# A change to a kernel

A Trainium2 kernel in Tile. Each change is traced through the code before it is run; then its result is given, and at the end why.

## The inputs

From the reference program:

~~~python
D_MODEL = 1024
BATCH = 1
SEQ = 256
DEPTH = 1
CONV_DIM = 1024
CONV_K = 31
HG_HEADS = 8
HG_DK = 128
HG_DV = 128
HG_CHUNK = 64
HG_KDIM = HG_HEADS * HG_DK
HG_VDIM = HG_HEADS * HG_DV
OFF_CA = 0
OFF_CB = OFF_CA + CONV_DIM
OFF_Q = OFF_CB + CONV_DIM
OFF_F = OFF_Q + HG_KDIM
OFF_I = OFF_F + HG_KDIM
OFF_G = OFF_I + HG_VDIM
OFF_GC = OFF_G + HG_VDIM
OFF_GH = OFF_GC + D_MODEL
IN_COLS = OFF_GH + D_MODEL
N_EXPERTS = 32
TOP_K = 4
D_FF = 1024
SWIGLU_ALPHA = 1.702
SWIGLU_LIMIT = 7.0
MOE_BLOCK = 256
EPS = 1e-6
N_MOD = 6
kernel_name = "hybrid_conv_hgrn2_moe_adaln_block"
_drawn_inputs = setup_inputs
def setup_inputs(seed: int = 0) -> dict:
    key = jax.random.key(seed)
    ks = jax.random.split(key, 24)
    n = jax.random.normal
    f32 = jnp.float32
    D, L = D_MODEL, DEPTH
    return {
        "x": n(ks[0], (BATCH, SEQ, D), f32),
        "c": n(ks[1], (BATCH, D), f32),
        "w_ada": n(ks[2], (L, D, N_MOD * D), f32) * (0.5 * D ** -0.5),
        "b_ada": n(ks[3], (L, N_MOD * D), f32) * 0.01,
        "g_mix": 1.0 + 0.02 * n(ks[4], (L, D), f32),
        "w_in": n(ks[5], (L, D, IN_COLS), f32) * D ** -0.5,
        "conv_dw": n(ks[6], (L, CONV_K, CONV_DIM), f32) * CONV_K ** -0.5,
        "conv_dw_bias": n(ks[7], (L, CONV_DIM), f32) * 0.01,
        "conv_ln_g": 1.0 + 0.02 * n(ks[8], (L, CONV_DIM), f32),
        "conv_ln_b": n(ks[9], (L, CONV_DIM), f32) * 0.01,
        "w_conv_out": n(ks[10], (L, CONV_DIM, D), f32) * CONV_DIM ** -0.5,
        "lb_param": n(ks[11], (L + 1, HG_KDIM), f32) * 0.5,
        "hgrn_norm_g": 1.0 + 0.02 * n(ks[12], (L, HG_DV), f32),
        "w_hgrn_out": n(ks[13], (L, HG_VDIM, D), f32) * HG_VDIM ** -0.5,
        "w_out": n(ks[14], (L, D, D), f32) * D ** -0.5,
        "g_ffn": 1.0 + 0.02 * n(ks[15], (L, D), f32),
        "w_router": n(ks[16], (L, D, N_EXPERTS), f32) * D ** -0.5,
        "b_router": n(ks[17], (L, N_EXPERTS), f32) * 0.01,
        "w1": n(ks[18], (L, N_EXPERTS, D, 2 * D_FF), f32) * D ** -0.5,
        "b1": n(ks[19], (L, N_EXPERTS, 2 * D_FF), f32) * 0.01,
        "w2": n(ks[20], (L, N_EXPERTS, D_FF, D), f32) * D_FF ** -0.5,
        "b2": n(ks[21], (L, N_EXPERTS, D), f32) * 0.01,
        "g_final": 1.0 + 0.02 * n(ks[22], (D,), f32),
    }
def setup_inputs(seed=0):
    import zlib
    import numpy as np
    out = dict(_drawn_inputs(seed))
    spreads = {}
    factors = {'b_ada': 3.66,
     'g_mix': 6.29,
     'conv_dw_bias': 64.0,
     'conv_ln_g': 64.0,
     'conv_ln_b': 200.0,
     'hgrn_norm_g': 8.0,
     'g_ffn': 14.17,
     'b_router': 42.226,
     'b1': 55.27,
     'b2': 200.0,
     'g_final': 22.481}
    for name, (base, spread) in spreads.items():
        noise = np.random.default_rng([zlib.crc32(name.encode()), seed]).standard_normal(out[name].shape)
        drawn = base * np.exp(spread * noise) if base else spread * noise
        out[name] = __import__('jax').numpy.asarray(drawn.astype(out[name].dtype))
    for name, factor in factors.items():
        out[name] = (out[name] * factor).astype(out[name].dtype)
    return out
~~~

## The kernel

This version passes the check below. Parts that the changes do not touch are left out, as marked.

~~~python
from contextlib import ExitStack, contextmanager
import numpy as np
import concourse.bass as bass
import concourse.tile as tile
from concourse import mybir
from concourse._compat import with_exitstack
F32 = mybir.dt.float32
F32R = mybir.dt.float32r
BF16 = mybir.dt.bfloat16
I32 = mybir.dt.int32
AF = mybir.ActivationFunctionType
ALU = mybir.AluOpType
PSUM = bass.MemoryType.PSUM
P = 128
T = 256
NT = T // P
D = 1024
KT = D // P
E = 32
FF = 1024
CAP = 64
CONV_K = 31
HEADS = 8
TOP_K = 4
ALPHA = 1.702
LIMIT = 7.0
EPS = 1e-6
BIG = 3e38
NSLOT = 21
N_FIRST = 3
RELOAD_AFTER = 21
X2_AT = 16
SECTIONS = (1, 2, 3, 0)
MOD_AT = [6 + (3 * i) // 2 for i in range(16)]
MOD_EXTRA = {}
LOADS = ()
TRACE = None
TAPS = [2] * 6 + [12] * 8 + [8] * 8 + [12] * 10
LN_FROM = 25
SPLIT_DVE = (0, 2, 4, 6)
E_RUN = E
PR_GMIX = 0
PR_SH1 = 8
PR_SC1 = 16
PR_DWB = 24
PR_LNG = 32
PR_LNB = 40
PR_LB = 48
PR_NG = 64
PR_C = 65
PR_GFFN = 73
PR_SH2 = 81
PR_SC2 = 89
PR_DW = 97
PR_COLS = PR_DW + KT * CONV_K
CO_ID = 0
CO_TRI = 128
CO_IOTA = 256
CO_MASK = 384
N_MASK = 6
CO_SEL4 = CO_MASK + N_MASK * 32
CO_SELB = CO_SEL4 + 1
CO_LIM = CO_SELB + 3
CO_COLS = CO_LIM + E
EARLY_AT = (1, 2, 4, 5)
N_EARLY = len(EARLY_AT)
IN_ORDER = (
    [b for i in range(4) for b in (i, 4 + i)]
    + [8, 9, 12, 13, 10, 11, 14, 15]
    + [16, 17, 18, 19]
    + [20, 21, 22, 23]
    + [24, 25, 26, 27, 28, 29, 30, 31]
)
@with_exitstack
def block_kernel(ctx, tc, xT_d, x_d, prm_d, con_d, wada0_d, wada_d, bada_d, gfin_d, win_d, wco_d, who_d, wo_d,
                 wr_d, br_d, w1_d, b12_d, w2_d, out_d, dbg=None):
    nc = tc.nc
    dbg = dbg or {}
    fix = ctx.enter_context(tc.tile_pool(name="fix", bufs=1))
    big = ctx.enter_context(tc.tile_pool(name="big", bufs=NSLOT))
    med = ctx.enter_context(tc.tile_pool(name="med", bufs=10))
    sml = ctx.enter_context(tc.tile_pool(name="sml", bufs=1))
    psp = ctx.enter_context(tc.tile_pool(name="psp", bufs=8, space=PSUM))
    def dump(name, ap):
        if name in dbg:
            nc.gpsimd.dma_start(out=dbg[name], in_=ap)
    live = [0]
    pending = []
    loaded = {}
    plan = iter(LOADS)
    spare = None
    def note(*what):
        if TRACE is not None:
            TRACE.append(what)
    def take_slot(shape, name, dt):
        live[0] += 1
        assert live[0] <= NSLOT, name
        return big.tile(shape, dt, tag="s", name=name)
    def slot(shape, name, dt=F32):
        note("slot", name)
        return take_slot(shape, name, dt)
    def queue(key, shape, src, into=None):
        note("queue", key, into is None)
        pending.append((key, shape, src, into))
    def load():
        key, shape, src, into = pending.pop(0)
        t = into if into is not None else take_slot(shape, "w_" + "_".join(map(str, key)), src.dtype)
        nc.sync.dma_start(out=t, in_=src)
        loaded[key] = t
    def pump():
        note("pump")
        if spare is None:
            for _ in range(next(plan, 0)):
                load()
        else:
            while pending and live[0] < NSLOT - spare:
                load()
    def fetch(key):
        note("fetch", key)
        while key not in loaded:
            load()
        return loaded.pop(key)
    def free(n=1):
        note("free", n)
        live[0] -= n
        pump()
    def queue_blocks(nm, src, blocks):
        for b in blocks:
            queue((nm, b), [P, KT, 256], src[b])
    reused = {}
    def temp(name, dt=F32):
        return reused[name] if reused else med.tile([P, 512], dt, tag="t", name=name)
    def bank(name):
        return reused[name] if reused else psp.tile([P, 512], F32, tag="ps", name=name)
    br = fix.tile([32, E], F32, name="br")
    wr = med.tile([P, KT, E], F32, tag="owt", bufs=3, name="wr")
    bada = temp("bada")[:32, :]
    b12 = fix.tile([96, 3, FF], BF16, name="b12")
    hots = fix.tile([96, E], BF16, name="hots")
    def ada_chunks():
        for j in SECTIONS:
            for k2 in range(4):
                yield ("ada", j, k2), [P, 2, D], wada_d[k2 * 2 * P:(k2 + 1) * 2 * P, j * D:(j + 1) * D].rearrange(
                    "(k p) n -> p k n", p=P)
    chunks = ada_chunks()
    for kt in range(KT):
        queue(("ada0", kt), [P, KT, 256], wada0_d[kt])
        queue_blocks("in", win_d, [IN_ORDER[n] for n in range(N_EARLY) if EARLY_AT[n] == kt])
    for n in range(N_EARLY, len(IN_ORDER)):
        queue_blocks("in", win_d, IN_ORDER[n:n + 1])
        if n == MOD_AT[0]:
            queue(("bada",), None, bada_d, bada)
        if n in MOD_AT:
            queue(*next(chunks))
    queue(("b12",), [96, FF], b12_d)
    queue(("wr",), None, wr_d, wr)
    queue(("br",), None, br_d, br)
    queue_blocks("ho", who_d, range(4))
    queue_blocks("co", wco_d, range(4))
    queue(("x",), [P, NT, D], x_d.rearrange("(t p) d -> p t d", p=P))
    queue_blocks("wo", wo_d, range(4))
    for e in range(E_RUN):
        for kt in range(KT):
            queue(("w1", e, kt), [P, 2 * FF], w1_d[e, kt * P:(kt + 1) * P, :])
        for k2 in range(4):
            queue(("w2", e, k2), [P, 2, D], w2_d[e, k2 * 2 * P:(k2 + 1) * 2 * P, :].rearrange("(k p) d -> p k d", p=P))
    queue(("gfin",), [P, D], gfin_d.partition_broadcast(P))
    xT = slot([P, KT, T], "xT")
    nc.sync.dma_start(out=xT, in_=xT_d.rearrange("(k p) t -> p k t", p=P))
    prm = fix.tile([P, PR_COLS], F32, name="prm")
    nc.scalar.dma_start(out=prm, in_=prm_d)
    con = fix.tile([P, CO_COLS], F32, name="con")
    nc.scalar.dma_start(out=con, in_=con_d)
    pump()
    ident = con[:, CO_ID:CO_ID + P]
    tri = fix.tile([P, P], BF16, name="tri")
    ones16 = fix.tile([P, P], BF16, name="ones16")
    iota = con[:, CO_IOTA:CO_IOTA + P]
    masks = con[:, CO_MASK:CO_SEL4].bitcast(I32).rearrange("p (m j) -> p m j", m=N_MASK)
    sel4 = con[:, CO_SEL4:CO_SEL4 + 1]
    selb = [con[:, CO_SELB + b:CO_SELB + b + 1] for b in range(2)]
    ones = fix.tile([P, P], F32, name="ones")
    nc.vector.memset(ones, 1.0)
    eps = fix.tile([P, 1], F32, name="eps")
    nc.vector.memset(eps, EPS)
    def rsqrt_mean(dst, src, n):
        nc.scalar.activation(dst, src, AF.Sqrt, bias=eps[:dst.shape[0]], scale=1.0 / n)
        nc.vector.reciprocal(out=dst, in_=dst)
    order = tc.manual_schedule(engines={mybir.EngineType.PE, mybir.EngineType.Activation, mybir.EngineType.DVE})
    order.__enter__()
    xsq = slot([P, KT, T], "xsq")
    nc.scalar.activation(xsq, xT, AF.Square)
    csig = sml.tile([P, KT], F32, name="csig")
    nc.scalar.activation(csig, prm[:, PR_C:PR_C + KT], AF.Sigmoid)
    nc.vector.tensor_tensor(out=csig, in0=csig, in1=prm[:, PR_C:PR_C + KT], op=ALU.mult)
    cact = med.tile([P, KT, 32], F32, tag="owt", bufs=3, name="cact")
    nc.vector.tensor_copy(cact, csig.unsqueeze(2).to_broadcast([P, KT, 32]))
    def column_parts(src, name):
        part = bank(name + "p")
        for i in range(2):
            for g in range(4):
                nc.tensor.matmul(part[g * 32:(g + 1) * 32, :T], lhsT=ones[:, 0:32], rhs=src[:, 2 * g + i, :],
                                 start=i == 0, stop=i == 1)
        sb = temp(name + "s")
        nc.scalar.copy(out=sb[:, :T], in_=part[:, :T])
        return sb
    def column_total(sb, name):
        full = bank(name)
        nc.tensor.matmul(full[:, :T], lhsT=sel4.to_broadcast([P, P]), rhs=sb[:, :T], start=True, stop=True)
        return full[:, :T]
    ss = column_total(column_parts(xsq, "ss"), "ss")
    free()
    rs = temp("rs")
    rsqrt_mean(rs[:, :T], ss, D)
    lbp = prm[:, PR_LB:PR_LB + 16].rearrange("p (l k) -> p l k", l=2)
    lbx = sml.tile([P, KT], F32, name="lbx")
    lbe = sml.tile([P, 2, KT], F32, name="lbe")
    lbv = fix.tile([P, 2, KT], F32, name="lbv")
    nc.vector.tensor_tensor(out=lbx, in0=lbp[:, 0, :], in1=lbp[:, 1, :], op=ALU.max)
    nc.vector.tensor_tensor(out=lbe, in0=lbp, in1=lbx.unsqueeze(1).to_broadcast([P, 2, KT]), op=ALU.subtract)
    nc.scalar.activation(lbe, lbe, AF.Exp)
    nc.vector.tensor_tensor(out=lbx, in0=lbe[:, 0, :], in1=lbe[:, 1, :], op=ALU.add)
    nc.vector.reciprocal(out=lbx, in_=lbx)
    nc.vector.tensor_tensor(out=lbv, in0=lbe, in1=lbx.unsqueeze(1).to_broadcast([P, 2, KT]), op=ALU.mult)
    sc1b = fix.tile([P, KT], F32, name="sc1b")
    nc.vector.tensor_scalar(out=sc1b, in0=prm[:, PR_SC1:PR_SC1 + KT], scalar1=1.0, scalar2=None, op0=ALU.add)
    sh1 = fix.tile([P, KT], F32, name="sh1")
    s1 = fix.tile([P, KT], F32, name="s1")
    hh = slot([P, KT, T], "hh", F32R)
    hl = slot([P, KT, T], "hl", F32R)
    def mod_first(kt):
        w = fetch(("ada0", kt))
        m = bank("mod0")
        for i in range(2):
            for g in range(4):
                nc.tensor.matmul(m[g * 32:(g + 1) * 32, :256], lhsT=cact[:, 2 * g + i, :], rhs=w[:, 2 * g + i, :],
                                 start=i == 0, stop=i == 1)
        free()
        sb = temp("mod0s")
        nc.scalar.copy(out=sb[:, :256], in_=m[:, :256])
        return sb
    def h_tile(kt, sb):
        mt = bank("mt")
        for i in range(2):
            nc.tensor.matmul(mt[:, i:i + 1], lhsT=sb[:, i * P:(i + 1) * P], rhs=sel4, start=True, stop=True)
        col = slice(kt, kt + 1)
        nc.vector.tensor_tensor(out=sh1[:, col], in0=mt[:, 0:1], in1=prm[:, PR_SH1 + kt:PR_SH1 + kt + 1], op=ALU.add)
        nc.vector.scalar_tensor_tensor(out=s1[:, col], in0=mt[:, 1:2], scalar=sc1b[:, col],
                                       in1=prm[:, PR_GMIX + kt:PR_GMIX + kt + 1], op0=ALU.add, op1=ALU.mult)
        nc.vector.scalar_tensor_tensor(out=xT[:, kt, :], in0=xT[:, kt, :], scalar=s1[:, col], in1=rs[:, :T],
                                       op0=ALU.mult, op1=ALU.mult)
        nc.scalar.activation(hh[:, kt, :], xT[:, kt, :], AF.Identity, bias=sh1[:, col])
        nc.vector.scalar_tensor_tensor(out=hl[:, kt, :], in0=xT[:, kt, :], scalar=sh1[:, col],
                                       in1=hh[:, kt, :].bitcast(F32), op0=ALU.add, op1=ALU.subtract)
    sh2 = fix.tile([P, KT], F32, name="sh2")
    g2 = fix.tile([P, KT], F32, name="g2")
    ga2 = fix.tile([P, 512], F32, name="ga2")
    ga1 = None
    def mod_section(j):
        nonlocal ga1
        m = bank(f"mod{j}")
        for k2 in range(4):
            w = fetch(("ada", j, k2))
            if k2 == 0 and j in (0, 3):
                for b in range(2):
                    nc.tensor.matmul(m[b * 32:(b + 1) * 32, :],
                                     lhsT=ident[:32, 4 + 2 * j + b:5 + 2 * j + b].to_broadcast([32, 32]),
                                     rhs=bada, start=True, stop=False)
            for h in range(2):
                for b in range(2):
                    g = 2 * h + b
                    nc.tensor.matmul(m[g * 32:(g + 1) * 32, :], lhsT=cact[:, 2 * k2 + h, :],
                                     rhs=w[:, h, b * 512:(b + 1) * 512], start=k2 == 0 and (h == 1 or j in (1, 2)), stop=k2 == 3)
            free()
            yield
        sb = temp(f"mods{j}")
        nc.scalar.copy(out=sb, in_=m)
        yield
        if j in (1, 2):
            mt = bank("mt")
            for kt in range(KT):
                nc.tensor.matmul(mt[:, kt:kt + 1], lhsT=sb[:, (kt % 4) * P:(kt % 4 + 1) * P], rhs=selb[kt // 4],
                                 start=True, stop=True)
            if j == 1:
                nc.vector.tensor_tensor(out=sh2, in0=mt[:, :KT], in1=prm[:, PR_SH2:PR_SH2 + KT], op=ALU.add)
            else:
                nc.vector.scalar_tensor_tensor(out=g2, in0=mt[:, :KT], scalar=1.0, in1=prm[:, PR_SC2:PR_SC2 + KT],
                                               op0=ALU.add, op1=ALU.add)
                nc.vector.tensor_tensor(out=g2, in0=g2, in1=prm[:, PR_GFFN:PR_GFFN + KT], op=ALU.mult)
        elif j == 0:
            ga1 = [temp("ga1") for _ in range(2)]
            for b in range(2):
                other = temp("ga1b")
                nc.gpsimd.partition_broadcast(ga1[b], sb[b * 32:b * 32 + 1, :])
                nc.gpsimd.partition_broadcast(other, sb[b * 32 + 64:b * 32 + 65, :])
                nc.vector.tensor_tensor(out=ga1[b], in0=ga1[b], in1=other, op=ALU.add)
        else:
            bb = bank("bb")
            for b in range(2):
                nc.tensor.matmul(bb[b * 64:(b + 1) * 64, :], lhsT=selb[b].to_broadcast([P, 64]), rhs=sb,
                                 start=True, stop=True)
            nc.scalar.copy(out=ga2, in_=bb)
        yield
    parts = {}
    def split_weight(key, eng):
        if key in parts:
            return
        w = fetch(key)
        wh = slot([P, KT, 256], "wh", F32R)
        wl = slot([P, KT, 256], "wl", F32R)
        for i in range(0, KT, 4):
            ks = slice(i, i + 4)
            nc.scalar.copy(out=wh[:, ks, :], in_=w[:, ks, :])
            eng.tensor_tensor(out=wl[:, ks, :], in0=w[:, ks, :], in1=wh[:, ks, :].bitcast(F32), op=ALU.subtract)
        free()
        parts[key] = wh, wl
    units = [("in", b) for b in IN_ORDER] + [(nm, b) for nm in ("ho", "co", "wo") for b in range(4)]
    def split_unit(n):
        if n < len(units):
            split_weight(units[n], nc.vector if n in SPLIT_DVE else nc.gpsimd)
    def split(src, name):
        h = slot([P, KT, T], name + "h", F32R)
        l = slot([P, KT, T], name + "l", F32R)
        for kt in range(KT):
            nc.scalar.copy(out=h[:, kt, :], in_=src[:, kt, :])
            nc.vector.tensor_tensor(out=l[:, kt, :], in0=src[:, kt, :], in1=h[:, kt, :].bitcast(F32), op=ALU.subtract)
        return h, l
    def prod_kt(out, kt, wh, wl, ah, al, cols, toks, tokens_out, first=True):
        pairs = ((wh, ah), (wh, al), (wl, ah)) if not tokens_out else ((wh, ah), (wl, ah), (wh, al))
        for i, (w, a) in enumerate(pairs):
            lt, rh = w[:, kt, cols], a[:, kt, toks]
            if tokens_out:
                lt, rh = rh, lt
            nc.tensor.matmul(out, lhsT=lt, rhs=rh, start=first and kt == 0 and i == 0, stop=kt == KT - 1 and i == 2,
                             skip_group_check=not first)
    def block_product(key, ah, al, name, tokens_out=False):
        wh, wl = parts.pop(key)
        ps = bank(name).rearrange("p (m t) -> p m t", m=2)
        for m in range(2):
            ms, full = slice(m * P, (m + 1) * P), slice(0, 256)
            for kt in range(KT):
                prod_kt(ps[:, m, :], kt, wh, wl, ah, al, full if tokens_out else ms, ms if tokens_out else full, tokens_out)
        free(2)
        return ps
    def flat(ap):
        return ap.rearrange("p a b -> p (a b)")
    def step(jobs, n):
        while n > 0 and jobs:
            try:
                next(jobs[0])
                n -= 1
            except StopIteration:
                jobs.pop(0)
    u = [None] * 4
    cv = slot([P, KT, T], "cv")
    def conv_taps(i):
        for m in range(2):
            ct = 2 * i + m
            for s in range(CONV_K):
                tap = prm[:, PR_DW + ct * CONV_K + CONV_K - 1 - s:PR_DW + ct * CONV_K + CONV_K - s]
                if s == 0:
                    nc.vector.tensor_scalar(out=cv[:, ct, :], in0=u[i][:, m, :], scalar1=tap,
                                            scalar2=prm[:, PR_DWB + ct:PR_DWB + ct + 1], op0=ALU.mult, op1=ALU.add)
                else:
                    nc.vector.scalar_tensor_tensor(out=cv[:, ct, s:], in0=u[i][:, m, :T - s], scalar=tap,
                                                   in1=cv[:, ct, s:], op0=ALU.mult, op1=ALU.add)
                yield
    q = k = f = None
    at = [None, None]
    def hgrn_half(hb):
        at[hb] = slot([P, 2048], f"at{hb}")
# ... lines 372 to 377 left out
        def level32(i):
            ps = bank("lv")[:, 0:256].rearrange("p (n t) -> p n t", t=32)
            for h in range(4):
                for j in range(2):
                    for g in range(4):
                        c = j * P + g * 32
                        nc.tensor.matmul(ps[g * 32:(g + 1) * 32, h * 2 + j, :], lhsT=kv[:, h, c:c + 32],
                                         rhs=qv[:, h, c:c + 32], start=True, stop=True)
            nc.vector.copy_predicated(a32f, masks[:, i, :].unsqueeze(1).to_broadcast([P, 8, 32]), ps)
# ... lines 387 to 447 left out
        nc.scalar.copy(out=a[:, :, 1, :], in_=ps)
# ... lines 449 to 466 left out
        nc.scalar.copy(out=sb[:, :T], in_=part[:, :T])
# ... lines 468 to 492 left out
        def square_sums(hp, osq):
            nc.tensor.matmul(oss[hp * 32:(hp + 1) * 32, :], lhsT=ones[:, 0:32], rhs=osq, start=True, stop=True)
        before = None
# ... lines 496 to 530 left out
    rbs = fix.tile([P, E], F32, name="rbs")
    def prepare():
        raw = fetch(("b12",))
        for i in range(3):
            b16 = med.tile([96, FF], BF16, tag="t", name="b16")
# ... lines 536 to 550 left out
        for kt in range(KT):
# ... lines 552 to 683 left out
        nc.scalar.copy(out=mh[:, cs, :], in_=mg[:, cs, :])
# ... lines 685 to 689 left out
    warm = sml.tile([P, 1], F32, name="warm")
    part_ss = sml.tile([P, NT, 4], F32, name="part_ss")
    lg = [bank(f"lg{t}")[:, 0:E] for t in range(NT)]
    def route_part(b):
        tp = bank("tp").rearrange("p (k t j) -> p k t j", k=2, t=NT)
        for kk in range(2):
            for t in range(NT):
                kt = 2 * b + kk
                nc.tensor.transpose(tp[:, kk, t, :], x2[:, t, kt * P:(kt + 1) * P], ident)
        x2T[b] = temp("x2T").rearrange("p (k t) -> p k t", k=2)
        nc.scalar.copy(out=x2T[b], in_=tp.rearrange("p k t j -> p k (t j)"))
    def logits_part(b):
        for t in range(NT):
            for kk in range(2):
                kt = 2 * b + kk
                nc.tensor.matmul(lg[t], lhsT=x2T[b][:, kk, t * P:(t + 1) * P], rhs=wr[:, kt, :],
                                 start=kt == 0, stop=kt == KT - 1)
# ... lines 707 to 728 left out
    r2 = sml.tile([P, NT], F32, name="r2")
    nc.vector.tensor_reduce(out=r2, in_=part_ss, axis=mybir.AxisListType.X, op=ALU.add)
    rsqrt_mean(r2, r2, D)
    def small(name, shape=(P, NT, E), dt=F32):
        return sml.tile(list(shape), dt, tag=name, name=name)
    def wide(ap, n=E):
        return ap.unsqueeze(2).to_broadcast([P, NT, n])
# ... lines 736 to 766 left out
    nc.vector.reciprocal(out=wsum, in_=wsum)
# ... lines 768 to 773 left out
    most = small("most", (P, 1))
    mosti = small("mosti", (P, 1), I32)
    nc.vector.tensor_reduce(out=most, in_=rest, axis=mybir.AxisListType.X, op=ALU.max)
    nc.vector.tensor_copy(mosti, most)
    dump("wt", wt)
    dump("pos", pos)
    acc = [[bank(f"acc{t}{g}") for g in range(2)] for t in range(NT)]
    @contextmanager
    def within():
        o, x, a, b = (temp("arm") for _ in range(4))
        p, u, v_ = (bank("arm_ps") for _ in range(3))
        reused.update(o=o, xg=x, gl=a, li=b, si=o, xg_ps=p, wt_ps=p, u_gl=u, u_lin=v_, ta=u, yp=p, ys0=a, ys1=b)
        yield
        reused.clear()
    def hot_tokens(places, weights):
        n = len(places)
        o = temp("o")[:, :2 * NT * n * CAP].rearrange("p (o t s) -> p o t s", o=2, t=NT)
        for k, by in ((0, None), (1, weights)):
            for t in range(NT):
                for i in range(n):
                    nc.vector.tensor_scalar(out=o[:, k, t, i * CAP:(i + 1) * CAP], in0=iota[:, 0:CAP],
                                            scalar1=places[i][t], scalar2=by[i][t] if by else r2[:, t:t + 1],
                                            op0=ALU.is_equal, op1=ALU.mult)
        return o
    def gather(o, owt):
        n = o.shape[3] // CAP
        xg = [None] * KT
        for h in range(n):
            ks = range(h * KT // n, (h + 1) * KT // n)
            ps = bank("xg_ps").rearrange("p (k s) -> p k s", s=n * CAP)
            sb = temp("xg").rearrange("p (k s) -> p k s", s=n * CAP)
            for i, kt in enumerate(ks):
                for t in range(NT):
                    nc.tensor.matmul(ps[:, i, :], lhsT=x2[:, t, kt * P:(kt + 1) * P], rhs=o[:, 0, t, :],
                                     start=t == 0, stop=t == NT - 1)
            for i, kt in enumerate(ks):
                nc.vector.tensor_scalar(out=sb[:, i, :], in0=ps[:, i, :], scalar1=g2[:, kt:kt + 1],
                                        scalar2=sh2[:, kt:kt + 1], op0=ALU.mult, op1=ALU.add)
                xg[kt] = sb[:, i, :]
        wt_ps = bank("wt_ps")[:n * CAP, 0:T]
        for t in range(NT):
            nc.tensor.transpose(wt_ps[:, t * P:(t + 1) * P], o[:, 1, t, :], ident)
        nc.scalar.copy(out=owt[:n * CAP, :], in_=wt_ps)
        return xg
    def first_layer(xg, i, w1s, hot):
        up = [bank("u_gl"), bank("u_lin")]
        for nb in range(2):
            for g in range(2):
                nc.tensor.matmul(up[nb][g * 64:(g + 1) * 64, :], lhsT=hot, rhs=b12[:, nb, g * 512:(g + 1) * 512],
                                 start=True, stop=False)
        for kt in range(KT):
            w = w1s(kt)
            for nb in range(2):
                for g in range(2):
                    c = nb * FF + g * 512
                    nc.tensor.matmul(up[nb][g * 64:(g + 1) * 64, :], lhsT=xg[kt][:, i * CAP:(i + 1) * CAP],
                                     rhs=w[:, c:c + 512], start=False, stop=kt == KT - 1)
        gl = temp("gl")
        li = temp("li")
        si = temp("si")
        nc.vector.tensor_scalar(out=gl, in0=up[0], scalar1=LIMIT, scalar2=None, op0=ALU.min)
        nc.scalar.activation(si, gl, AF.Sigmoid, scale=ALPHA)
        nc.vector.tensor_scalar(out=li, in0=up[1], scalar1=LIMIT, scalar2=-LIMIT, op0=ALU.min, op1=ALU.max)
        nc.vector.scalar_tensor_tensor(out=li, in0=li, scalar=1.0, in1=gl, op0=ALU.add, op1=ALU.mult)
        nc.vector.tensor_tensor(out=li, in0=li, in1=si, op=ALU.mult)
        return li
    def turn(li, at_):
        ta = bank("ta")
        for j in range(4):
            nc.tensor.transpose(ta[:, j * P:(j + 1) * P], li[:, j * P:(j + 1) * P], ident)
        nc.scalar.copy(out=at_, in_=ta)
    def second_layer(at_, w2s, hot):
        aT = at_.rearrange("p (j g s) -> p j g s", j=4, g=2)
        yp = bank("yp")
        for g in range(2):
            nc.tensor.matmul(yp[g * 64:(g + 1) * 64, :], lhsT=hot, rhs=b12[:, 2, g * 512:(g + 1) * 512],
                             start=True, stop=False)
        for k2 in range(4):
            w = w2s(k2)
            for kk in range(2):
                kt = k2 * 2 + kk
                for g in range(2):
                    nc.tensor.matmul(yp[g * 64:(g + 1) * 64, :], lhsT=aT[:, kt % 4, kt // 4, :],
                                     rhs=w[:, kk, g * 512:(g + 1) * 512], start=False, stop=kt == KT - 1)
        return yp
    def scale(yp, ys, i):
        for g in range(2):
            gs = slice(g * 64, (g + 1) * 64)
            nc.vector.tensor_tensor(out=ys[g][i * CAP:(i + 1) * CAP, :], in0=yp[gs, :], in1=ga2[gs, :], op=ALU.mult)
    def scatter(owt, ys, n, first=False, last=False):
        for t in range(NT):
            for g in range(2):
                nc.tensor.matmul(acc[t][g], lhsT=owt[:n * CAP, t * P:(t + 1) * P], rhs=ys[g][:n * CAP, :],
                                 start=first, stop=last)
    def back():
        return med.tile([P, T], F32, tag="owt", bufs=3, name="owt")
    def columns(src, e):
        return [src[:, t, e:e + 1] for t in range(NT)]
    def hot_of(e):
        return hots[:, e:e + 1].to_broadcast([96, CAP])
    def hot_pair(p):
        es = range(2 * p, 2 * p + 2)
        return hot_tokens([columns(pos, e) for e in es], [columns(wt, e) for e in es])
    def gather_pair(o):
        owt = back()
        return gather(o, owt), owt
    def shifted(src, by, nm):
        to = med.tile([P, NT], F32, tag="shifted", bufs=2, name=nm)
        nc.vector.tensor_scalar(out=to, in0=src, scalar1=-float(by), scalar2=None, op0=ALU.add)
        return [to[:, t:t + 1] for t in range(NT)]
    def reload():
        thot = small("thot", (P, E))
        tsel = sml.tile([P, NT, E], F32, tag="left", name="tsel")
        tpos = small("tpos", (P, NT))
        twt = small("twt", (P, NT))
        tcnt = small("tcnt", (P, 1))
        tcnti = small("tcnti", (P, 1), I32)
        ctr = small("ctr", (P, 1))
        thots = med.tile([96, CAP], BF16, tag="thots", bufs=1, name="thots")
        tat = temp("tat")
        def pick(dst, src):
            nc.vector.tensor_tensor(out=tsel, in0=src, in1=thot.unsqueeze(1).to_broadcast([P, NT, E]), op=ALU.mult)
            nc.vector.tensor_reduce(out=dst, in_=tsel, axis=mybir.AxisListType.X, op=ALU.add)
        for b in range(3):
            with tc.If(nc.values_load(mosti[0:1, 0:1]) > b * CAP):
                nc.vector.memset(ctr, 1.0)
                with tc.For_i(0, E, 1) as e:
                    nc.vector.tensor_scalar(out=thot, in0=iota[:, 0:E], scalar1=ctr, scalar2=None, op0=ALU.is_equal)
                    nc.vector.tensor_scalar(out=ctr, in0=ctr, scalar1=1.0, scalar2=None, op0=ALU.add)
                    nc.vector.tensor_tensor(out=tsel[:, 0, :], in0=rest, in1=thot, op=ALU.mult)
                    nc.vector.tensor_reduce(out=tcnt, in_=tsel[:, 0, :], axis=mybir.AxisListType.X, op=ALU.add)
                    nc.vector.tensor_copy(tcnti, tcnt)
                    with tc.If(nc.values_load(tcnti[0:1, 0:1]) > b * CAP):
                        pick(tpos, pos)
                        pick(twt, wt)
                        nc.vector.tensor_tensor(out=tsel[:, 0, :], in0=lim, in1=thot, op=ALU.mult)
                        nc.vector.tensor_reduce(out=tcnt, in_=tsel[:, 0, :], axis=mybir.AxisListType.X, op=ALU.add)
                        nc.vector.tensor_scalar(out=tpos, in0=tpos, scalar1=tcnt, scalar2=-float(b * CAP),
                                                op0=ALU.subtract, op1=ALU.add)
                        nc.vector.tensor_tensor(out=tsel[:96, 0, :], in0=ident[:96, 0:E], in1=thot[:96, :], op=ALU.mult)
                        for i in range(1, 3):
                            qs = slice(i * 32, (i + 1) * 32)
                            nc.vector.tensor_tensor(out=tsel[qs, 0, :], in0=ident[qs, qs], in1=thot[qs, :], op=ALU.mult)
                        nc.vector.tensor_reduce(out=tcnt[:96], in_=tsel[:96, 0, :], axis=mybir.AxisListType.X, op=ALU.add)
                        nc.vector.tensor_copy(thots, tcnt[:96].to_broadcast([96, CAP]))
                        owt = back()
                        ring = [slot([P, 2 * FF], f"r{i}") for i in range(3)]
                        turns = [0]
                        def again():
                            w = ring[turns[0] % 3]
                            turns[0] += 1
                            return w
                        def w1s(kt):
                            w = again()
                            nc.sync.dma_start(out=w, in_=w1_d[bass.ds(e, 1), kt * P:(kt + 1) * P, :].rearrange(
                                "o p f -> p (o f)"))
                            return w
                        def w2s(k2):
                            w = again().rearrange("p (k d) -> p k d", k=2)
                            nc.sync.dma_start(out=w, in_=w2_d[bass.ds(e, 1), k2 * 2 * P:(k2 + 1) * 2 * P, :].rearrange(
                                "o (k p) d -> p (o k) d", p=P))
                            return w
                        with within():
                            xg = gather(hot_tokens([[tpos[:, t:t + 1] for t in range(NT)]],
                                                   [[twt[:, t:t + 1] for t in range(NT)]]), owt)
                            turn(first_layer(xg, 0, w1s, thots), tat)
                            ys = [temp(f"ys{g}") for g in range(2)]
                            scale(second_layer(tat, w2s, thots), ys, 0)
                            scatter(owt, ys, 1)
                        free(3)
    def take(key):
        w = fetch(key)
        free()
        return w
    def keep(held, key):
        held.append(fetch(key))
        return held[-1]
    spare = 0
    order = tc.manual_schedule(engines={mybir.EngineType.PE})
    order.__enter__()
    nxt = gather_pair(hot_pair(0))
    for e in range(E_RUN):
        i = e % 2
        if i == 0:
            xg, owt = nxt
        hot = hot_of(e)
        spare = 3 if e == RELOAD_AFTER else 0
        w1h, w2h = [], []
        if i == 1 and e + 1 < E_RUN:
            o = hot_pair(e // 2 + 1)
        li = first_layer(xg, i, lambda kt: keep(w1h, ("w1", e, kt)) if e >= N_FIRST else take(("w1", e, kt)), hot)
        if e >= N_FIRST:
            at2 = temp("at2")
            owt2 = back()
            more = nc.values_load(cnt[0:1, e:e + 1])
            with tc.If(more > CAP):
                with within():
                    xg2 = gather(hot_tokens([shifted(pos[:, :, e], CAP, "pos2")], [columns(wt, e)]), owt2)
                    turn(first_layer(xg2, 0, lambda kt: w1h[kt], hot), at2)
            free(KT)
        if i == 0 and e > 0:
            scatter(*before, 2, e == 2)
        if i == 1 and e + 1 < E_RUN:
            nxt = gather_pair(o)
        at_ = temp("actT")
        turn(li, at_)
        if e == X2_AT:
            for t in range(NT):
                for g in range(2):
                    nc.tensor.matmul(acc[t][g], lhsT=ident, rhs=x2[:, t, g * 512:(g + 1) * 512], start=False, stop=False)
        yp = second_layer(at_, lambda k2: keep(w2h, ("w2", e, k2)) if e >= N_FIRST else take(("w2", e, k2)), hot)
        if i == 0:
            ys = [temp(f"ys{g}") for g in range(2)]
        scale(yp, ys, i)
        before = owt, ys
        if e >= N_FIRST:
            with tc.If(more > CAP):
                ys2 = [temp(f"ys{g}") for g in range(2)]
                scale(second_layer(at2, lambda k2: w2h[k2], hot), ys2, 0)
                scatter(owt2, ys2, 1)
            free(4)
        if e == RELOAD_AFTER:
            reload()
    scatter(*before, 2, last=True)
    order.__exit__(None, None, None)
    gfin = fetch(("gfin",))
    fin = slot([P, NT, D], "fin")
    fss = small("fss", (P, NT, 2))
    fr = small("fr", (P, NT))
    for t in range(NT):
        for g in range(2):
            sq = temp("fsq")
            nc.scalar.activation(sq, acc[t][g], AF.Square, accum_out=fss[:, t, g:g + 1])
        nc.vector.tensor_reduce(out=fr[:, t:t + 1], in_=fss[:, t, :], axis=mybir.AxisListType.X, op=ALU.add)
        rsqrt_mean(fr[:, t:t + 1], fr[:, t:t + 1], D)
        for g in range(2):
            nc.vector.scalar_tensor_tensor(out=fin[:, t, g * 512:(g + 1) * 512], in0=acc[t][g], scalar=fr[:, t:t + 1],
                                           in1=gfin[:, g * 512:(g + 1) * 512], op0=ALU.mult, op1=ALU.mult)
        nc.sync.dma_start(out=out_d[t * P:(t + 1) * P, :], in_=fin[:, t, :])
def _constants():
    con = np.zeros((P, CO_COLS), np.float32)
    con[:, CO_ID:CO_ID + P] = np.eye(P)
    con[:, CO_TRI:CO_TRI + P] = np.triu(np.ones((P, P)), 1)
    con[:, CO_IOTA:CO_IOTA + P] = np.arange(P) % CAP + 1
    s = np.arange(P)[:, None] % 32
    t = np.arange(32)[None, :]
    x = s ^ t
    con_i = con.view(np.int32)
    con_i[:, CO_MASK:CO_MASK + 32] = s == t
    for i, b in enumerate((1, 2, 4, 8, 16)):
        con_i[:, CO_MASK + (i + 1) * 32:CO_MASK + (i + 2) * 32] = (x >= b) & (x < 2 * b) & (t > s)
    con[::32, CO_SEL4] = 1.0
    for b in range(2):
        con[b * 32::64, CO_SELB + b] = 1.0
    con[:, CO_LIM:CO_LIM + N_FIRST] = CAP
    con[:, CO_LIM + N_FIRST:] = 2 * CAP
    return con
def layout(inputs):
    f = {n: np.asarray(a) for n, a in inputs.items()}
    def ch(a):
        return np.moveaxis(a.reshape(*a.shape[:-1], KT, P), -1, 0).reshape(P, -1)
    x = f["x"].reshape(T, D)
    prm = np.zeros((P, PR_COLS), np.float32)
    ada = f["b_ada"].reshape(6, D)
    for col, a in ((PR_GMIX, f["g_mix"][0]), (PR_SH1, ada[0]), (PR_SC1, ada[1]), (PR_DWB, f["conv_dw_bias"][0]),
                   (PR_LNG, f["conv_ln_g"][0]), (PR_LNB, f["conv_ln_b"][0]), (PR_LB, f["lb_param"]),
                   (PR_C, f["c"][0]), (PR_SH2, ada[3]), (PR_SC2, ada[4]), (PR_GFFN, f["g_ffn"][0])):
        c = ch(a)
        prm[:, col:col + c.shape[1]] = c
    prm[:, PR_NG] = f["hgrn_norm_g"][0]
    prm[:, PR_DW:] = f["conv_dw"][0].reshape(CONV_K, KT, P).transpose(2, 1, 0).reshape(P, -1)
    bada = np.zeros((32, 512), np.float32)
    bada[:12] = f["b_ada"].reshape(12, 512)
    br = np.zeros((32, E), np.float32)
    br[0] = f["b_router"][0]
    def blocks(w):
        return w.reshape(KT, P, -1, 256).transpose(2, 1, 0, 3)
    wada = f["w_ada"][0]
    return dict(
        xT=x.T, x=x, prm=prm, con=_constants(), wada0=blocks(wada[:, :2 * D].reshape(D, 2, KT, P).transpose(0, 2, 1, 3).reshape(D, 2 * D)), wada=wada[:, 2 * D:], bada=bada, gfin=f["g_final"],
        win=blocks(f["w_in"][0]), wco=blocks(f["w_conv_out"][0]), who=blocks(f["w_hgrn_out"][0]), wo=blocks(f["w_out"][0]),
        wr=f["w_router"][0].reshape(KT, P, E).transpose(1, 0, 2), br=br, w1=f["w1"][0],
        b12=np.concatenate([f["b1"][0][:, :FF], f["b1"][0][:, FF:], f["b2"][0]], 0), w2=f["w2"][0])
def kernel(**inputs):
    import concourse.bacc as bacc
    from concourse.bass_utils import run_bass_kernel_spmd
    nc = bacc.Bacc("TRN2", target_bir_lowering=False, num_devices=1)
    arrays, args = {}, []
    for name, a in layout(inputs).items():
        a = np.ascontiguousarray(a)
        arrays[f"in_{name}_dram"] = a
        args.append(nc.dram_tensor(f"in_{name}_dram", a.shape, mybir.dt.from_np(a.dtype), kind="ExternalInput").ap())
    args.append(nc.dram_tensor("out_0_dram", (T, D), F32, kind="ExternalOutput").ap())
    with tile.TileContext(nc) as tc:
        block_kernel(tc, *args)
    r = run_bass_kernel_spmd(nc, [arrays], core_ids=[0])
    return r.results[0]["out_0_dram"].reshape(1, T, D)
~~~

## The check

Each version is built for the chip and then run in the instruction-level simulator with its race detector on. The run must end, and the outputs must be finite and agree with the reference within bounds. A version can fail by a data race, a semaphore race, a deadlock, NaN or inf, wrong values, a read of memory that it has not written, or a refusal by the build. The simulator fills memory that was never written with NaN and refuses most reads of bytes that still belong to an earlier tile. Tile gives a tile its slot at its first write; tiles of one tag take their slots in the order in which the code first writes them, while other ready work may be reordered; a deadlock over slots is found when the kernel is built.

## Change 1, to the kernel above

~~~diff
--- before.py
+++ after.py
@@ -29,6 +29,7 @@
 NSLOT = 21
 N_FIRST = 3
 RELOAD_AFTER = 21
+LAST_W2 = ((0, (0, 1, 2, 3)), (0, (4, 5, 6, 7)), (1, (0, 1, 2, 3)), (1, (4, 5)), (1, (6, 7)))
 X2_AT = 16
 SECTIONS = (1, 2, 3, 0)
 MOD_AT = [6 + (3 * i) // 2 for i in range(16)]
@@ -104,6 +105,8 @@
         pending.append((key, shape, src, into))
     def load():
         key, shape, src, into = pending.pop(0)
+        if isinstance(into, tuple):
+            into[0][into[1]] = into = temp("_".join(map(str, key)))
         t = into if into is not None else take_slot(shape, "w_" + "_".join(map(str, key)), src.dtype)
         nc.sync.dma_start(out=t, in_=src)
         loaded[key] = t
@@ -159,12 +162,20 @@
     queue_blocks("co", wco_d, range(4))
     queue(("x",), [P, NT, D], x_d.rearrange("(t p) d -> p t d", p=P))
     queue_blocks("wo", wo_d, range(4))
+    gfin = [None] * 2
     for e in range(E_RUN):
+        if e == E_RUN - 1:
+            for g in range(2):
+                queue(("gfin", g), None, gfin_d[g * 512:(g + 1) * 512].partition_broadcast(P), (gfin, g))
         for kt in range(KT):
             queue(("w1", e, kt), [P, 2 * FF], w1_d[e, kt * P:(kt + 1) * P, :])
-        for k2 in range(4):
-            queue(("w2", e, k2), [P, 2, D], w2_d[e, k2 * 2 * P:(k2 + 1) * 2 * P, :].rearrange("(k p) d -> p k d", p=P))
-    queue(("gfin",), [P, D], gfin_d.partition_broadcast(P))
+        if e < E_RUN - 1:
+            for k2 in range(4):
+                queue(("w2", e, k2), [P, 2, D], w2_d[e, k2 * 2 * P:(k2 + 1) * 2 * P, :].rearrange("(k p) d -> p k d", p=P))
+        else:
+            for g, ks in LAST_W2:
+                queue(("w2", e, g, ks[0]), [P, len(ks), 512],
+                      w2_d[e, ks[0] * P:(ks[-1] + 1) * P, g * 512:(g + 1) * 512].rearrange("(k p) d -> p k d", p=P))
     xT = slot([P, KT, T], "xT")
     nc.sync.dma_start(out=xT, in_=xT_d.rearrange("(k p) t -> p k t", p=P))
     prm = fix.tile([P, PR_COLS], F32, name="prm")
@@ -959,10 +970,16 @@
         hot = hot_of(e)
         spare = 3 if e == RELOAD_AFTER else 0
         w1h, w2h = [], []
+        if e == E_RUN - 1:
+            for g in range(2):
+                fetch(("gfin", g))
+            owtx = back()
+            ga2x = [temp("ga2x") for _ in range(2)]
         if i == 1 and e + 1 < E_RUN:
             o = hot_pair(e // 2 + 1)
-        li = first_layer(xg, i, lambda kt: keep(w1h, ("w1", e, kt)) if e >= N_FIRST else take(("w1", e, kt)), hot)
-        if e >= N_FIRST:
+        inline = N_FIRST <= e < E_RUN - 1
+        li = first_layer(xg, i, lambda kt: keep(w1h, ("w1", e, kt)) if inline else take(("w1", e, kt)), hot)
+        if inline:
             at2 = temp("at2")
             owt2 = back()
             more = nc.values_load(cnt[0:1, e:e + 1])
@@ -971,6 +988,12 @@
                     xg2 = gather(hot_tokens([shifted(pos[:, :, e], CAP, "pos2")], [columns(wt, e)]), owt2)
                     turn(first_layer(xg2, 0, lambda kt: w1h[kt], hot), at2)
             free(KT)
+        if e == E_RUN - 1:
+            scatter(*before, 1)
+            for h in range(2):
+                nc.scalar.copy(out=owtx[h * 64:(h + 1) * 64, :], in_=owt[64:128, :])
+                for g in range(2):
+                    nc.scalar.copy(out=ga2x[g][h * 64:(h + 1) * 64, :], in_=ga2[g * 64:(g + 1) * 64, :])
         if i == 0 and e > 0:
             scatter(*before, 2, e == 2)
         if i == 1 and e + 1 < E_RUN:
@@ -981,12 +1004,14 @@
             for t in range(NT):
                 for g in range(2):
                     nc.tensor.matmul(acc[t][g], lhsT=ident, rhs=x2[:, t, g * 512:(g + 1) * 512], start=False, stop=False)
-        yp = second_layer(at_, lambda k2: keep(w2h, ("w2", e, k2)) if e >= N_FIRST else take(("w2", e, k2)), hot)
+        if e == E_RUN - 1:
+            break
+        yp = second_layer(at_, lambda k2: keep(w2h, ("w2", e, k2)) if inline else take(("w2", e, k2)), hot)
         if i == 0:
             ys = [temp(f"ys{g}") for g in range(2)]
         scale(yp, ys, i)
         before = owt, ys
-        if e >= N_FIRST:
+        if inline:
             with tc.If(more > CAP):
                 ys2 = [temp(f"ys{g}") for g in range(2)]
                 scale(second_layer(at2, lambda k2: w2h[k2], hot), ys2, 0)
@@ -994,22 +1019,44 @@
             free(4)
         if e == RELOAD_AFTER:
             reload()
-    scatter(*before, 2, last=True)
+    aT = at_.rearrange("p (j g s) -> p j g s", j=4, g=2)
+    fss = [[small(f"fss{t}{g}", (P, 1)) for g in range(2)] for t in range(NT)]
+    fr = [small(f"fr{t}", (P, 1)) for t in range(NT)]
+    held = [None] * 2
+    yp = [bank(f"yp{g}") for g in range(2)]
+    def finish_half(g):
+        y = temp("ysl")
+        nc.vector.tensor_tensor(out=y, in0=yp[g], in1=ga2x[g], op=ALU.mult)
+        for t in range(NT):
+            nc.tensor.matmul(acc[t][g], lhsT=owtx[:, t * P:(t + 1) * P], rhs=y, start=False, stop=True)
+    def norm_first():
+        for t in range(NT):
+            nc.scalar.activation(temp("fsq"), acc[t][0], AF.Square, accum_out=fss[t][0])
+            held[t] = temp("held")
+            nc.vector.tensor_tensor(out=held[t], in0=acc[t][0], in1=gfin[0], op=ALU.mult)
+            nc.vector.tensor_scalar(out=fss[t][0], in0=fss[t][0], scalar1=1.0 / D, scalar2=EPS, op0=ALU.mult, op1=ALU.add)
+    for n, (g, ks) in enumerate(LAST_W2):
+        w = take(("w2", e, g, ks[0]))
+        for kt in ks:
+            if kt == 0:
+                nc.tensor.matmul(yp[g][0:64, :], lhsT=hot, rhs=b12[:, 2, g * 512:(g + 1) * 512], start=True, stop=False)
+            rows = slice(kt % 2 * 64, kt % 2 * 64 + 64)
+            nc.tensor.matmul(yp[g][rows, :], lhsT=aT[:, kt % 4, kt // 4, :], rhs=w[:, kt - ks[0], :],
+                             start=kt == 1, stop=kt >= KT - 2)
+        if g == 1 and ks[0] == 0:
+            finish_half(0)
+            norm_first()
+    finish_half(1)
     order.__exit__(None, None, None)
-    gfin = fetch(("gfin",))
-    fin = slot([P, NT, D], "fin")
-    fss = small("fss", (P, NT, 2))
-    fr = small("fr", (P, NT))
     for t in range(NT):
-        for g in range(2):
-            sq = temp("fsq")
-            nc.scalar.activation(sq, acc[t][g], AF.Square, accum_out=fss[:, t, g:g + 1])
-        nc.vector.tensor_reduce(out=fr[:, t:t + 1], in_=fss[:, t, :], axis=mybir.AxisListType.X, op=ALU.add)
-        rsqrt_mean(fr[:, t:t + 1], fr[:, t:t + 1], D)
-        for g in range(2):
-            nc.vector.scalar_tensor_tensor(out=fin[:, t, g * 512:(g + 1) * 512], in0=acc[t][g], scalar=fr[:, t:t + 1],
-                                           in1=gfin[:, g * 512:(g + 1) * 512], op0=ALU.mult, op1=ALU.mult)
-        nc.sync.dma_start(out=out_d[t * P:(t + 1) * P, :], in_=fin[:, t, :])
+        nc.scalar.activation(temp("fsq"), acc[t][1], AF.Square, accum_out=fss[t][1])
+        nc.scalar.activation(fr[t], fss[t][1], AF.Sqrt, bias=fss[t][0], scale=1.0 / D)
+        nc.vector.reciprocal(out=fr[t], in_=fr[t])
+        fin = temp("fin")
+        nc.scalar.activation(held[t], held[t], AF.Copy, scale=fr[t])
+        nc.vector.scalar_tensor_tensor(out=fin, in0=acc[t][1], scalar=fr[t], in1=gfin[1], op0=ALU.mult, op1=ALU.mult)
+        nc.scalar.dma_start(out=out_d[t * P:(t + 1) * P, 0:512], in_=held[t])
+        nc.sync.dma_start(out=out_d[t * P:(t + 1) * P, 512:1024], in_=fin)
 def _constants():
     con = np.zeros((P, CO_COLS), np.float32)
     con[:, CO_ID:CO_ID + P] = np.eye(P)
@@ -1027,6 +1074,7 @@
         con[b * 32::64, CO_SELB + b] = 1.0
     con[:, CO_LIM:CO_LIM + N_FIRST] = CAP
     con[:, CO_LIM + N_FIRST:] = 2 * CAP
+    con[:, CO_LIM + E - 1] = CAP
     return con
 def layout(inputs):
     f = {n: np.asarray(a) for n, a in inputs.items()}
~~~

### Trace

1. Hunks in order.
- `LAST_W2`: five pieces (g, ks) of expert 31's w2.
- `load`: a tuple `into` makes a `temp` (tag "t", `bufs=10`) at load time.
- Queue: two `gfin` halves before expert 31's w1; w2 pieces of shape `[P, len(ks), 512]` (tag "s"); the old `gfin` slot goes.
- Loop head: at e=31 fetch `gfin`, declare `owtx` (tag "owt", `bufs=3`) and two `ga2x` (tag "t"); `inline` excludes e=31.
- At e=31: `scatter(*before, 1)`, ScalarE copies into `owtx` and `ga2x`; then `break` after `turn`.
- Tail: `yp` two banks (tag "ps", 8), `finish_half`, `norm_first`, new norm and four stores.
- `_constants`: limit of expert 31 becomes `CAP`.

2. When is `gfin` written, and what is live then? `load` pops in queue order and `pump` runs `while pending and live[0] < NSLOT - spare`. The `gfin` loads add nothing to `live`. They sit behind ("w2", 30, 3), so they go out at a `free` during e=29 or 30, after `reload` at e=21. Both tiles are held to the tail. Is `reused` active at such a load, which would raise a KeyError in `temp`? `free(KT)` stands after the `with within():` block, and inside it `w1h[kt]` is read without a fetch. `reused` is empty at every pump of e=29 and 30.

3. Can ten "t" slots hold e=29 and e=30 with two more? Worst case, both `gfin` live from e=29. At e=29 (i=1): `xg` of pair 14 (2), `ys` (2), `o` (1), `gfin` (2) make 7. `first_layer` adds `gl`, `si`, `li`; `xg` pair 14 dies with the last matmul before `li` is written, so 5+3=8. After that `li` remains: 6. The If adds `at2` and four `arm`: 11. That exceeds ten, so the load point matters and is counted next.

4. Where exactly does the load fall? Each expert before the last takes 12 "s" slots, NSLOT is 21, and `x2` may hold one or more. At e=29 before `free(KT)`: w1 of 29 (8) and w2 of 29 (4) are live, leaving at most 9: w1 of 30 (8) and ("w2", 30, 0). `gfin` lies behind ("w2", 30, 3), so it is not yet loaded during the first If of e=29; that If stays at 9 as in the passing code. At `free(KT)` eight slots open: the rest of w2 of 30 (3, or 4 plus missing w1 tiles), then `gfin`. So `gfin` loads at `free(KT)` of e=29 unless five or more other slots are held. The suspicion of step 3 does not hold for e=29.

5. Rest of e=29: `gfin` 2, `ys` 2, `li`, `o`, `at2` = 7. `gather_pair(o)` writes two `xg`: 9, then `o` dies: 8. `at_` makes 9, `li` dies: 8. `second_layer` ends `at_`: 7 (`gfin` 2, `ys` 2, `at2`, `xg` 2). The second If adds `ys2` (2): 9. It fits.

6. First If of e=30 (i=0). Live on entry:
- `gfin` 2, read in the tail.
- `xg` of pair 15: 2, since `gather` with n=2 makes one `temp("xg")` per h, read again at e=31.
- `ys` of pair 14: 2, read by `scatter(*before, 2, e == 2)`, which comes after the If.
- `li` 1, read by `turn(li, at_)` after the If.
That is 7. Inside: `at2` and `arm` o, x, a, b. Are all five live at once? o is written by `hot_tokens` and reused as `si`; x holds `xg`; a is `gl`, b is `li`. x's last read is the final matmul of `first_layer`, before `li` is written. `at2` is written by `turn`, after a, o and x are finished. If slots are taken at first write and released at last access inside the block, the peak is 7+2 (o, x), then 7+3 (o, a, b) = 10, then 7+2 (b, `at2`). That fits exactly. If the block needs all five at once, since an If is scheduled as one unit, the need is 12. The passing code has 5+5 = 10 here, exactly `bufs=10`, with `o` absent. At odd e the passing count is `ys` 2, `o`, `li` plus 5 = 9. The match of 10 with the pool size, and tiles declared before `tc.If`, suggest that the five are held across the block, yet `within()` declares the `arm` tiles inside the If. The Trainium skill does not say how slots are released in a conditional block.

7. Could the `gfin` writes simply come later? They are first writes of tag "t" and the code issues them before those of e=30's `gl`, `li`, `arm`. Tag order is code order, so both slots are taken before the If. The `fetch(("gfin", g))` at e=31 only pops the dictionary; it does not move the load. The readers of `gfin` follow the If on the engines, as do the readers of `xg`, `ys`, `li`. If twelve are needed, the arm tiles wait for releases that lie behind them.

8. PSUM at the tail: `acc` 4 and `yp` 2 make 6 of 8. For g=0: kt=0 bias matmul `start=True` on partitions 0:64, then kt=0 adds there; kt=1 has `start=kt == 1` on 64:128. The Trainium skill, PSUM — Partial Sum Buffer, says a first matmul clears bits only on the quadrants it writes, so the lower group survives. kt=6 and kt=7 stop each half. The bias enters once.

9. Values. `owtx` both halves copy `owt[64:128, :]`, expert 31's rows of pair 15, written in `gather`. `ga2x[g]` repeats `ga2[g*64:(g+1)*64]` on 128 partitions. `finish_half` contracts 128 partitions and so sums even and odd kt. `scatter(*before, 1)` uses `owt[:64]` and `ys[g][:64]` of expert 30, written by `scale(yp, ys, 0)`. Norm: `Sqrt(fss1/D + fss0/D + EPS)` equals the old formula. `held` times `fr` gives columns 0:512. Correct.

10. Tag "owt": pair 15's `owt`, `owtx`, and `owt2` of e=30 already finished: within 3. Tag "t" at e=31: `gfin` 2, `xg` 2, `ys` 2, `gl`/`si`/`li` 3 = 9; `ga2x` are written after the scatter frees `ys`. Tail: `gfin` 2, `ga2x` 2, `at_`, `held` 2, `ysl`, `fsq` = 9. Last loop: `gfin[1]`, `held` 2, `fsq`, `fin`. All fit.

11. Overflow of expert 31 moves to `reload` through `con[:, CO_LIM + E - 1] = CAP`; `tpos` subtracts `lim`. The lines forming `rest` are left out. The `Copy` with `scale=fr[t]` takes a `[P, 1]` fp32 pointer, which the Trainium skill, ScalarE: Activation LUTs, allows for scale.

12. Weighing. Values, PSUM flags and first writes close. The open place is step 6: ten slots are exactly enough under release at last access, two short if the block holds all five. The printed lines give lifetimes of which at most three overlap, and slots are given at first write, so the count is 10 of 10. The riskiest access is the write of `li` (arm b) in e=30's If; it needs x released after its last matmul, `rhs=w[:, c:c + 512], start=False, stop=kt == KT - 1`. The forecast is a pass, with a build-time slot deadlock as the main alternative.

Verdict before the run: it passes the check (chance of passing: 57 in 100).

### Result

The version deadlocked.

~~~text
DeadlockException: Deadlock detected!
Tile w_w2_31_0_0_11933 (needed by I-11934, InstDMACopy from kernel.py::111) is waiting for a slot of tag 's' of pool 'big' (bufs=21); all of that tag's slots are held by w_w1_30_0_11445, w_w1_30_1_11447, w_w1_30_2_11449, w_w1_30_3_11451, w_w1_30_4_11515, w_w1_30_5_11517, w_w1_30_6_11519, w_w1_30_7_11521, w_w1_31_0_11686, w_w1_31_1_11688, w_w1_31_2_11690, w_w1_31_3_11692, w_w1_31_4_11783, w_w1_31_5_11785, w_w1_31_6_11787, w_w1_31_7_11789, w_w2_30_0_11674, w_w2_30_1_11676, w_w2_30_2_11678, w_w2_30_3_11680, w_x_3763.
Tile arm_11847 (needed by I-11846, BassTileConditionalBlock from kernel.py::986) is waiting for a slot of tag 't' of pool 'med' (bufs=10); only 7 of that tag's slots are held (by gfin_0_11682, gfin_1_11684, li_11830, xg_11696, xg_11710, ys0_11483, ys1_11484), but this control-flow block can't start until as many are free as its body uses.
If the tiles on a line above must be live at the same time, raise bufs= for their tag or give some of them another tag.
  line 1115, in kernel: with tile.TileContext(nc) as tc:
~~~

## Trying a fix

Steps 6 and 7 found it: `gfin_0`, `gfin_1`, `li`, two `xg` and two `ys` hold 7 of 10 "t" slots, while the block needs `at2` and four `arm`. The `gfin` queue position set it off. Both loads must follow this If; queueing them after w1 of expert 31 supplies that.

~~~diff
--- before.py
+++ after.py
@@ -165,9 +165,9 @@
     gfin = [None] * 2
     for e in range(E_RUN):
+        for kt in range(KT):
+            queue(("w1", e, kt), [P, 2 * FF], w1_d[e, kt * P:(kt + 1) * P, :])
         if e == E_RUN - 1:
             for g in range(2):
                 queue(("gfin", g), None, gfin_d[g * 512:(g + 1) * 512].partition_broadcast(P), (gfin, g))
-        for kt in range(KT):
-            queue(("w1", e, kt), [P, 2 * FF], w1_d[e, kt * P:(kt + 1) * P, :])
         if e < E_RUN - 1:
             for k2 in range(4):
~~~

The "s" list counts 8 + 4 tiles of expert 30, 8 of expert 31 and `w_x`: 21, so `pump` stops before `gfin` until `free(KT)` after the If. The first If then sees 5 held plus 5 needed, exactly 10. The second sees 7 held (with `gfin` and `at2`) plus two `ys2`. At e=31 the peak is 9. The remaining risk is a fault in the tail that the deadlock hid. Chance of passing: 84 in 100.

The patched version passed the check.

The run confirms that queueing `gfin` behind expert 31's w1 removes the slot wait and that the changed tail runs and agrees with the reference; it was not run on a chip. The patch cures the fault for the check and keeps the change whole. It gives up only the lead of the two `gfin` loads, which now also wait for the e=30 block's slots. That If fits with none to spare, and only because `live` holds `pump` back; a larger `NSLOT` could bring the fault back. "Both loads must follow this If" holds only while both tiles stay in tag "t" with ten slots; the message names other ways, a larger `bufs` or another tag.

## Why change 1 failed

Three were free and at most three of the body's five tiles overlap, yet the block did not start, so tiles whose uses do not overlap are still counted separately. All holders at that If are read after the block, so none frees. The first kernel was protected by holding only 5 there: 5+5 met `bufs=10`. The "s" line is a consequence, since expert 30's w1 tiles are read inside the stalled block.

On a chip. The build stops while the instructions are being ordered, so no program exists and nothing reaches a chip.

The trace in hindsight. Step 6 counted the holders exactly and found both readings, 10 and 12. Step 12 chose the wrong one: "slots are given at first write, so the count is 10 of 10". It assumed that the block may start when only as many slots are free as its tiles hold at one time; the message denies this. The printed code hinted the other way: `within()` takes a fixed `range(4)` of `arm` tiles and maps `si=o`, `gl=a`, `ys0=a`, `li=b`, `ys1=b` onto them by hand, which saves slots only if the block's tiles are counted together. Step 7 had already described the cycle.

Step 4 placed the load rightly, and step 5 is counted correctly: the second If of e=29 fits with 9. Step 3 had counted `at2` and the four `arm` tiles together, the rule step 12 then dropped. Step 10 has `ga2x` written only after the scatter frees `ys`, but only TensorE is held to program order there and the ScalarE copies do not depend on the scatter. Its total survives: `gfin` 2, `ys` 2, `gl`/`si`/`li` 3 and `ga2x` 2 make 9, since the `xg` tiles are finished before `li` is written.

To carry over. When a change adds a tile to a tag that a `tc.If` or other control-flow body also uses, find where the tile is first written and last used. For each such block in between, add the tiles held across it to all tiles of that tag first written in the body, those declared before it included, and compare the sum with `bufs`.
